# A change to a kernel

A Trainium2 kernel in Tile. Each change is traced through the code before it is run; then its result is given, and at the end why.

## The inputs

From the reference program:

~~~python
D_MODEL = 1024
BATCH = 1
SEQ = 256
DEPTH = 2
GRID_W = 64
CTX_LEN = 256
BRANCH_W = 512
N_BRANCH = 3
ATT_HEADS = 4
ATT_DH = 64
ATT_DV = 2 * ATT_DH
ATT_QK = ATT_HEADS * 2 * ATT_DH
Q_BLOCK = 128
ROPE_BASE = 10000.0
LRU_BLOCKS = 8
LRU_BS = BRANCH_W // LRU_BLOCKS
LRU_C = 8.0
CONV_W = 4
SSD_HEADDIM = 64
SSD_HEADS = BRANCH_W // SSD_HEADDIM
SSD_GROUPS = 2
SSD_HPG = SSD_HEADS // SSD_GROUPS
SSD_STATE = 128
SSD_CHUNK = 128
SSD_XBC = BRANCH_W + 2 * SSD_GROUPS * SSD_STATE
N_DIR = 2
N_EXPERTS = 64
TOP_K = 8
N_GROUPS = 8
TOPK_GROUPS = 4
EXPERT_F = 256
SHARED_F = 256
ROUTED_SCALE = 2.5
MOE_BLOCK = 128
DN_ALPHA = (2 * DEPTH) ** 0.25
DN_BETA = (8 * DEPTH) ** -0.25
LN_EPS = 1e-5
RMS_EPS = 1e-6
IN_WIDTHS = (ATT_QK, ATT_QK, ATT_HEADS * ATT_DV,
             BRANCH_W, BRANCH_W,
             BRANCH_W, SSD_XBC, N_DIR * SSD_HEADS,
             N_BRANCH * D_MODEL)
IN_SPLITS = tuple(int(s) for s in np.cumsum(IN_WIDTHS)[:-1])
IN_TOTAL = int(sum(IN_WIDTHS))
~~~

The reference program's inputs, by name, type and shape:

~~~text
x: float32 [1, 256, 1024]
c: float32 [1, 1024]
ctx: float32 [1, 256, 1024]
c_ctx: float32 [1024]
w_mod: float32 [2, 1024, 6144]
b_mod: float32 [2, 6144]
w_in: float32 [2, 1024, 7184]
lam_q: float32 [2, 2, 64]
lam_k: float32 [2, 2, 64]
attn_norm_g: float32 [2, 4, 128]
lru_conv_w: float32 [2, 4, 512]
lru_conv_b: float32 [2, 512]
lru_wa: float32 [2, 2, 8, 64, 64]
lru_ba: float32 [2, 2, 512]
lru_wi: float32 [2, 2, 8, 64, 64]
lru_bi: float32 [2, 2, 512]
lru_lambda: float32 [2, 2, 512]
ssd_conv_w: float32 [2, 4, 1024]
ssd_conv_b: float32 [2, 1024]
ssd_dt_bias: float32 [2, 2, 8]
ssd_a_log: float32 [2, 2, 8]
ssd_d: float32 [2, 8]
ssd_norm_g: float32 [2, 512]
w_branch: float32 [2, 3, 512, 1024]
w_out: float32 [2, 1024, 1024]
ln1_g: float32 [2, 1024]
ln1_b: float32 [2, 1024]
w_router: float32 [2, 1024, 64]
router_bias: float32 [2, 64]
w_up: float32 [2, 64, 1024, 512]
w_down: float32 [2, 64, 256, 1024]
ws_up: float32 [2, 1024, 512]
ws_down: float32 [2, 256, 1024]
ln2_g: float32 [2, 1024]
ln2_b: float32 [2, 1024]
~~~

## The kernel

This version passes the check below. Parts that the changes do not touch are left out, as marked.

~~~python
import math
from contextlib import ExitStack
import concourse.bass as bass
import concourse.tile as tile
from concourse import mybir
from concourse._compat import with_exitstack
from concourse.masks import make_identity
F32 = mybir.dt.float32
F32R = mybir.dt.float32r
I32 = mybir.dt.int32
AF = mybir.ActivationFunctionType
OP = mybir.AluOpType
AX = mybir.AxisListType
DEBUG = False
STOP = ""
P = 128
D = 1024
KD = D // P
SEQ = 256
CTX = 256
T = SEQ + CTX
DEPTH = 2
NE = 64
TOPK = 8
ALPHA = (2 * DEPTH) ** 0.25
LN_EPS = 1e-5
RMS_EPS = 1e-6
ROUTED = 2.5
C_Q, C_K, C_V, C_LX, C_LG, C_Z, C_XBC, C_DT, C_G = 0, 512, 1024, 1536, 2048, 2560, 3072, 4096, 4112
BIG = 1.0e30
SLOTS = {n: i for i, n in enumerate(
    ("H0", "H1", "L0", "L1", "WR0", "WR1", "WH0", "WH1", "WL0", "WL1", "WM", "XA", "XB", "U",
     "Q", "K", "V", "YD", "M0", "M1"))}
SWAP = {0: 14, 1: 15, 2: 16, 3: 17, 14: 0, 15: 1, 16: 2, 17: 3}
FIXED = 3
OVER = (0, -1)
CAPS = (((11, 128), (19, 104), (27, 88), (35, 80), (42, 72)), ((7, 128), (14, 96)))
EXTRA = ({}, {3: 64})
STEP_US = (2.3, 2.0)
def row_bc(ap, n, offset=0):
    return bass.AP(tensor=ap.tensor, offset=ap.offset + offset, ap=[[0, P], [1, n]])
def fold(ap, shape):
    if len(shape) == 2:
        return ap.rearrange("p (a b) -> p a b", a=shape[0])
    if len(shape) == 3:
        return ap.rearrange("p (a b c) -> p a b c", a=shape[0], b=shape[1])
    return ap
class Cells:
    def __init__(self, pool, name, n, size):
        self.pool, self.name, self.size, self.cur = pool, name, size, [None] * n
    def get(self, i, dt):
        if self.cur[i] is None or self.cur[i][1] is not dt:
            name = f"{self.name}{i}"
            self.cur[i] = (self.pool.tile([P, self.size], dt, name=name, tag=name), dt)
        return self.cur[i][0]
    def __getitem__(self, i):
        if isinstance(i, slice):
            return [self.get(j, F32) for j in range(i.start, i.stop)]
        return self.get(i, F32)
class Side:
    def __init__(self):
        self.q, self.credit, self.step = [], 0.0, 2.3
        self.slow, self.slow_credit, self.slow_step = None, 0.0, 9.0
    def add(self, g):
        self.q.append(g)
        return g
    def one(self):
        g = self.q.pop(0)
        try:
            next(g)
        except StopIteration:
            return
        self.q.append(g)
    def pump(self, us):
        self.slow_credit += us
        if self.slow is not None and self.slow_credit >= self.slow_step:
            self.slow_credit -= self.slow_step
            if next(self.slow, 0) == 0:
                self.slow = None
        self.credit += us
        while self.credit >= self.step:
            self.credit -= self.step
            if self.q:
                self.one()
    def need(self, *gens):
        while any(g in self.q for g in gens):
            for g in gens:
                if g in self.q:
                    try:
                        next(g)
                    except StopIteration:
                        self.q.remove(g)
    def finish(self):
        while self.slow is not None:
            if next(self.slow, 0) == 0:
                self.slow = None
            if self.q:
                self.one()
        while self.q:
            self.one()
@with_exitstack
def tile_kernel(ctx: ExitStack, tc: tile.TileContext, A: dict, out: bass.AP):
    nc = tc.nc
    V, S, G, PE, SP = nc.vector, nc.scalar, nc.gpsimd, nc.tensor, nc.sync
    def ddump(name, shape):
        return nc.dram_tensor("dbg_" + name, shape, F32, kind="ExternalOutput").ap() if DEBUG else None
    dram = ctx.enter_context(tc.tile_pool(name="dram", bufs=1, space=bass.MemoryType.DRAM))
    big = ctx.enter_context(tc.tile_pool(name="big", bufs=1))
    cp = ctx.enter_context(tc.tile_pool(name="cp", bufs=1))
    wk = ctx.enter_context(tc.tile_pool(name="wk", bufs=2))
    ps = ctx.enter_context(tc.tile_pool(name="ps", bufs=1, space=bass.MemoryType.PSUM))
    slots = Cells(big, "s", len(SLOTS), 2048)
    tt = Cells(big, "t", 13, 512)
    tms = [big.tile([P, 512], F32, name=f"tm{i}") for i in range(3)]
    banks = {"mm": [ps.tile([P, 512], F32, name=f"mm{i}") for i in range(2)],
             "sd": [ps.tile([P, 512], F32, name=f"sd{i}") for i in range(4)],
             "tr": [ps.tile([P, 512], F32, name=f"tr{i}") for i in range(2)]}
    turn = {"mm": 0, "sd": 0, "tr": 0, "tm": 0}
    def bank(k):
        b = banks[k][turn[k] % len(banks[k])]
        turn[k] += 1
        return b
    def tmp():
        turn["tm"] += 1
        return tms[turn["tm"] % 3]
    def view(t, off, shape):
        n = 1
        for s in shape:
            n *= s
        return fold(t[:, off:off + n], shape)
    def slot(l, name, shape, dt=F32, off=0):
        i = SLOTS[name]
        return view(slots.get(SWAP.get(i, i) if l else i, dt), off, shape)
    ident = cp.tile([P, P], F32, name="ident")
    make_identity(nc, ident)
    ones = cp.tile([P, P], F32, name="ones")
    V.memset(ones, 1.0)
    col_i = cp.tile([P, 256], F32, name="col_i")
    G.iota(col_i, pattern=[[1, 256]], base=0, channel_multiplier=0, allow_small_or_imprecise_dtypes=True)
    row_i = cp.tile([P, 1], F32, name="row_i")
    G.iota(row_i, pattern=[[0, 1]], base=0, channel_multiplier=1, allow_small_or_imprecise_dtypes=True)
    m_le, m_ge, m_gt, m_lt = [cp.tile([P, P], F32, name=f"mask{i}") for i in range(4)]
    for m, op in ((m_le, OP.is_ge), (m_ge, OP.is_le), (m_gt, OP.is_lt), (m_lt, OP.is_gt)):
        V.tensor_scalar(m, col_i[:, :P], row_i, None, op0=op)
    rowtok = cp.tile([P, 4], F32, name="rowtok")
    G.iota(rowtok, pattern=[[P, 4]], base=1, channel_multiplier=1, allow_small_or_imprecise_dtypes=True)
    tri8 = cp.tile([P, 8, 8], F32, name="tri8")
    G.iota(tri8, pattern=[[-1, 8], [1, 8]], base=0, channel_multiplier=0, allow_small_or_imprecise_dtypes=True)
    V.tensor_scalar(tri8, tri8, 0.0, None, op0=OP.is_lt)
    mhalf = cp.tile([P, 2], F32, name="mhalf")
    V.memset(mhalf, -0.5)
    pick = cp.tile([P, 16], F32, name="pick")
    V.tensor_reduce(pick, ident.rearrange("p (j m) -> p m j", m=32)[:, 0:16, :], axis=AX.X, op=OP.add)
    def rsqrt_small(o, i, scale, eps, n):
        V.tensor_scalar(o, i, scale, eps, op0=OP.mult, op1=OP.add)
        G.tensor_tensor(o, o, mhalf[:, :n], op=OP.pow)
    def row_loads(srcs, tile_, eng):
        o = 0
        for a in srcs:
            eng.dma_start(tile_[o:o + a.shape[0], :], a)
            o += a.shape[0]
        return o
    def turn_rows(rows, n, name):
        p = bank("tr")
        PE.transpose(p[:, :n], rows[:n, :], ident[:n, :n])
        t = cp.tile([P, n], F32, name=name)
        V.tensor_copy(t, p[:, :n])
        return t
# ... lines 169 to 171 left out
        V.tensor_tensor(e, e, i, op=OP.min)
        S.activation(e, e, AF.Exp)
        V.tensor_scalar(w, e, 2.0, None, op0=OP.add)
# ... lines 175 to 182 left out
        V.scalar_tensor_tensor(o, i, 0.0, e, op0=OP.max, op1=OP.add)
# ... lines 184 to 186 left out
    modc = [cp.tile([P, 48, 2], F32, name=f"modc{l}") for l in range(DEPTH)]
# ... lines 188 to 190 left out
    sT = cp.tile([P, KD, 32], F32, name="sT")
    V.memset(sT, 0.0)
    def mod_load(lc, w):
        l, c = lc
        SP.dma_start(w, A["w_mod"][l, :, c * 256:(c + 1) * 256].rearrange("(k p) f -> p k f", p=P))
    def mod_rows(w):
        p = bank("tr")
        for k in range(KD):
            j = k % 4
            PE.matmul(p[32 * j:32 * j + 32, :256], sT[:, k, :], w[:, k, :], start=k < 4, stop=k >= 4,
                      tile_position=(0, 32 * j))
        rows = wk.tile([P, 256], F32, name="mrows", tag="ra")
        S.activation(rows, p[:, :256], AF.Copy)
        return rows
    def mod_cols(lc, rows):
        l, c = lc
        p = bank("tr")
        for j in range(2):
            PE.matmul(p[:, 2 * j:2 * j + 2], rows[:, j * P:(j + 1) * P], pick[:, 0:2], start=True, stop=True)
        V.scalar_tensor_tensor(modc[l][:, 2 * c:2 * c + 2, :], p[:, :4].rearrange("p (j s) -> p j s", s=2),
                               1.0 if c // 4 in (1, 4) else 0.0,
                               bm[l][:, 2 * c:2 * c + 2, None].to_broadcast([P, 2, 2]), op0=OP.add, op1=OP.add)
# ... lines 213 to 227 left out
    def mod_row(dst, l, which, s):
        for h in range(2):
            p = bank("tr")
            for k in range(4):
                PE.transpose(p[:, k * P:(k + 1) * P],
                             modc[l][:, which * 8 + h * 4 + k, s:s + 1].to_broadcast([P, P]), ident)
            S.activation(dst[:, h * 512:(h + 1) * 512], p, AF.Copy)
            yield
# ... lines 236 to 250 left out
    sg0 = wk.tile([P, 16], F32, name="sg0", bufs=1)
# ... lines 252 to 255 left out
    rope = cp.tile([P, 2, 64], F32, name="rope")
    nsin = cp.tile([P, 2, 32], F32, name="nsin")
    LP = [None, None]
    def params(l, eng):
        q = {}
        rows = wk.tile([P, P], F32, name="rows", bufs=1)
# ... lines 262 to 277 left out
        sm = cp.tile([P, 40], F32, name=f"sm{l}")
# ... lines 279 to 282 left out
        lqm = wk.tile([P, 2], F32, name="ls", bufs=1)
# ... lines 284 to 308 left out
        spt = wk.tile([P, 32], F32, name="spt", bufs=1)
        neg = spt[:, 24:32]
        V.tensor_scalar(neg, pc[:, 36:44], -1.0, None, op0=OP.mult)
        nl = cp.tile([P, 2, 8], F32, name=f"nl{l}")
# ... lines 313 to 319 left out
        nlam = cp.tile([P, 1], F32, name=f"nlam{l}")
# ... lines 321 to 326 left out
    def hT_views(l):
        hi = [slot(l, n, (4, T), F32R) for n in ("H0", "H1")]
        lo = [slot(l, n, (4, T), F32R) for n in ("L0", "L1")]
        return lambda s, k: (hi, lo)[s][k // 4][:, k % 4, :]
    side = Side()
    state = {}
    dt = cp.tile([P, 4, 16], F32, name="dt")
    av = cp.tile([P, 4, 16], F32, name="av")
    dec = cp.tile([P, 4, 6, 8], F32, name="dec")
    class Main:
        def __init__(self, l, cols):
            self.l, self.cols, self.hl, self.raw, self.nl, self.ns = l, cols, {}, {}, 0, 0
        def load(self, upto):
            while self.nl < min(upto + 1, len(self.cols)):
                i = self.nl
                w = slot(self.l, f"WR{i % 2}", (KD, 256))
                c0 = self.cols[i]
                SP.dma_start(w, A["w_in"][self.l, :, c0:c0 + 256].rearrange("(k p) f -> p k f", p=P))
                self.raw[i] = w
                self.nl += 1
        def split(self, upto):
            while self.ns < min(upto + 1, len(self.cols)):
                i = self.ns
                w = self.raw.pop(i)
                hi = slot(self.l, f"WH{i % 2}", (KD, 256), F32R)
                lo = slot(self.l, f"WL{i % 2}", (KD, 256), F32R)
                for k in (0, 4):
                    S.activation(hi[:, k:k + 4, :], w[:, k:k + 4, :], AF.Copy)
                    V.tensor_sub(lo[:, k:k + 4, :], w[:, k:k + 4, :], hi[:, k:k + 4, :].bitcast(F32))
                self.hl[i] = (hi, lo)
                self.ns += 1
                self.load(self.ns + 1)
        def start(self):
            self.load(1)
        def next(self, i):
            self.split(i + 1)
            return self.hl.pop(i)
    def mixer(l, main, order, hT, pre, late):
        last = l == DEPTH - 1
        prm = LP[l]
        nb = 2 if last else 4
        TL = nb * P
        dts = view(tt[11], 0, (4, 16))
        masks = ((m_le, m_gt), (m_ge, m_lt))
        xA, xB = slot(l, "XA", (4, T)), slot(l, "XB", (4, T))
        u = slot(l, "U", (4, T))
        qT, kT, vt = slot(l, "Q", (4, TL)), slot(l, "K", (4, T)), slot(l, "V", (4, 512))
        yd = slot(l, "YD", (nb, 512))
        mgs = [slot(l, n, (4, TL)) for n in ("M0", "M1")]
        mg = lambda j: mgs[j // 4][:, j % 4, :]
        ya, yb, yc = [slot(l, n, (4, TL)) for n in ("XA", "U", "XB")]
        bd = slot(l, "M1", (2, 2, 256), off=1024)
        for i, nm in enumerate(("lru_wa", "lru_wi")):
            for d in range(2):
                src = A[nm][l, d].rearrange("(c two) k j -> two k c j", two=2)
                for h in range(2):
                    SP.dma_start(bd[h * 64:(h + 1) * 64, i, d, :].rearrange("p (c j) -> p c j", c=4), src[h])
        def xt(n):
            return xA[:, n, :] if n < 4 else xB[:, n - 4, :]
        def feat(w, j, n, p=None):
            p = bank("mm")
            c = slice(j * P, (j + 1) * P)
            for k in range(KD):
                PE.matmul(p[:, :n], w[0][:, k, c], hT(0, k)[:, :n], start=k == 0, stop=False)
                PE.matmul(p[:, :n], w[0][:, k, c], hT(1, k)[:, :n], start=False, stop=False)
                PE.matmul(p[:, :n], w[1][:, k, c], hT(0, k)[:, :n], start=False, stop=k == KD - 1)
            return p
        def tok(w, b, n=256):
            p = bank("mm")
            c = slice(b * P, (b + 1) * P)
            for k in range(KD):
                PE.matmul(p[:, :n], hT(0, k)[:, c], w[0][:, k, :n], start=k == 0, stop=False)
                PE.matmul(p[:, :n], hT(0, k)[:, c], w[1][:, k, :n], start=False, stop=False)
                PE.matmul(p[:, :n], hT(1, k)[:, c], w[0][:, k, :n], start=False, stop=k == KD - 1)
            return p
        def conv(o, p, cw, cb, n):
            S.activation(o, p, AF.Identity, bias=cb[:, n:n + 1], scale=cw[:, 2, n:n + 1])
            ov = o.rearrange("p (s t) -> p s t", s=2)
            pv = p.rearrange("p (s t) -> p s t", s=2)
            for j in (0, 1, 3):
                d = j - 2
                lo, hi = max(0, -d), 256 - max(0, d)
                V.scalar_tensor_tensor(ov[:, :, lo:hi], pv[:, :, lo + d:hi + d], cw[:, j, n:n + 1],
                                       ov[:, :, lo:hi], op0=OP.mult, op1=OP.add)
        def h8(ap):
            return ap.rearrange("p (h q) -> p h q", h=8)
        gt = [slot(l, "M0", (4, 512))[:, i, :] for i in range(4)] + [slot(l, "M1", (4, 512))[:, i, :] for i in range(2)]
        def lru_unit(n):
            for d in range(2):
# ... lines 416 to 441 left out
        def lru():
            for n in range(4):
                while n == 2 and "lx" not in state:
                    yield
                yield from lru_unit(n)
# ... lines 447 to 449 left out
        def ssd_block(b):
# ... lines 451 to 463 left out
            bt = wk.tile([P, 256], F32, name="bt", tag="rb", bufs=1)
# ... lines 465 to 505 left out
            for g in range(2):
                for d in range(2):
                    E = ams[2 * g + d]
# ... lines 509 to 520 left out
        def ssd_carry(d, b, s):
            t = tt[10 + d]
            V.tensor_mul(h8(t), h8(s), dec[:, b, 3 * d + 2, :, None].to_broadcast([P, 8, 64]))
            G.tensor_tensor(stt[d][b], stt[d][b], t, op=OP.add)
            return stt[d][b]
        def ssd_off(d, b):
            if b >= nb:
                return
            tk = slice(b * P, (b + 1) * P)
            p = bank("sd")
            for g in range(2):
                PE.matmul(p[:, g * 256:(g + 1) * 256], xt(6 + g)[:, tk], Sin[d][b][:, g * 256:(g + 1) * 256],
                          start=True, stop=True)
            t = tt[10 + d]
            V.tensor_mul(h8(t), h8(p), dec[:, b, 3 * d, :, None].to_broadcast([P, 8, 64]))
            G.tensor_tensor(yd[:, b, :], yd[:, b, :], t, op=OP.add)
# ... lines 537 to 562 left out
        def ssd_norm(b):
            tk = slice(b * P, (b + 1) * P)
            ss = wk.tile([P, 2], F32, name="ss", bufs=5)
# ... lines 566 to 580 left out
        def att_unit(h, b, e):
# ... lines 582 to 584 left out
            nm = wk.tile([P, 2], F32, name="nm", bufs=5)
            dn = wk.tile([P, 2], F32, name="dn", bufs=5)
# ... lines 587 to 612 left out
            ss = wk.tile([P, 1], F32, name="ass", bufs=5)
# ... lines 614 to 622 left out
        def att_worker(w):
            while units or "qkv" not in state:
                if not units:
                    yield
                    continue
                h, b = units.pop(0)
                yield from att_unit(h, b, tt[2 * w:2 * w + 2])
        wb = {}
        def load_wb(i):
            br, jq = divmod(i, 4)
            if i >= 12:
                return
            wb[i] = []
            for h in range(2):
                t = view(tt[9 + 2 * (i % 2) + h], 0, (2, 256))
                br_ = (1, 2, 0)[br]
                SP.dma_start(t, A["w_branch"][l, br_, h * 256:(h + 1) * 256, jq * 256:(jq + 1) * 256]
                             .rearrange("(k p) f -> p k f", p=P))
                wb[i].append(t)
        nw = TL / 512 * 5.2
        state.clear()
        LN = {}
        pend = []
        def flush():
            while pend:
                dst, r = pend.pop(0)
                pt = bank("tr")
                for h in range(2):
                    PE.transpose(pt[:, h * P:(h + 1) * P], r[:, h * P:(h + 1) * P], ident)
                V.tensor_copy(dst, pt[:, :256].rearrange("p (h t) -> p h t", h=2))
        for i, (kind, arg) in enumerate(order):
            w = main.next(i)
            if kind == "lx":
                for j in range(2):
                    n = 2 * arg + j
                    p = feat(w, j, T)
                    conv(u[:, n, :], p, prm["lcw"], prm["lcb"], n)
                    side.pump(5.2)
                if arg == 0:
                    g_lru = side.add(lru())
                else:
                    state["lx"] = 1
            elif kind == "xbc":
                if arg == 0:
                    wd = view(tt[8], 0, (KD, 32))
                    V.memset(wd, 0.0)
                    SP.dma_start(wd[:, :, :16], A["w_in"][l, :, C_DT:C_DT + 16].rearrange("(k p) f -> p k f", p=P))
                for j in range(2):
                    n = 2 * arg + j
                    p = feat(w, j, T)
                    conv(xt(n), p, prm["scw"], prm["scb"], n)
                    sg = tmp()
                    S.activation(sg, xt(n), AF.Sigmoid)
                    G.tensor_tensor(xt(n), xt(n), sg, op=OP.mult)
                    side.pump(5.2)
                if arg == 1:
                    p = bank("sd")
                    for q in range(2):
                        for k in range(KD):
                            c = 32 * (k % 4)
                            PE.matmul(p[c:c + 32, :], wd[:, k, :], hT(q, k).bitcast(F32), start=q == 0 and k < 4,
                                      stop=q == 1 and k >= 4, tile_position=(0, c))
                    S.activation(tt[9], p, AF.Copy)
                if arg == 2:
                    p = bank("sd")
                    for b in range(4):
                        PE.matmul(p[:, b * 16:(b + 1) * 16], tt[9][:, b * P:(b + 1) * P], pick, start=True, stop=True)
                    V.tensor_add(dts, p[:, :64].rearrange("p (b h) -> p b h", b=4),
                                 prm["dtb"][:, None, :].to_broadcast([P, 4, 16]))
                if arg == 3:
                    g_ssd = side.add(ssd())
            elif kind in "qk":
                if late and kind == "k" and arg == 0:
                    side.add(late)
                dst = (qT if kind == "q" else kT)[:, 2 * arg:2 * arg + 2, :]
# ... lines 698 to 713 left out
            elif kind == "v":
                for b in range(4):
                    p = tok(w, b)
                    S.activation(vt[:, b, arg * 256:(arg + 1) * 256], p[:, :256], AF.Copy)
                    flush()
                    side.pump(2.6)
                units += [(2 * arg + h, b) for b in range(nb) for h in range(2)]
                if arg == 1:
                    state["qkv"] = 1
            elif kind == "lg":
                side.need(g_lru)
                for j in range(2):
                    n = 2 * arg + j
                    p = feat(w, j, TL)
                    gl = tmp()
                    S.activation(gl[:, :TL], p[:, :TL], AF.Gelu_apprx_tanh)
                    G.tensor_tensor(yb[:, n, :], yb[:, n, :], gl[:, :TL], op=OP.mult)
                    side.pump(nw)
            elif kind == "z":
                side.need(g_ssd)
                for b in range(nb):
                    p = tok(w, b)[:, :256]
                    c = slice(arg * 256, (arg + 1) * 256)
                    z = tmp()
                    S.activation(z[:, :256], p, AF.Sigmoid)
                    V.tensor_mul(z[:, :256], z[:, :256], p)
                    G.tensor_tensor(yd[:, b, c], yd[:, b, c], z[:, :256], op=OP.mult)
                    if arg == 1:
                        LN.setdefault("norm", []).append(side.add(ssd_norm(b)))
                    side.pump(2.6)
            else:
                br, jq = arg
                ib = 4 * (1, 2, 0).index(br) + jq
                if ib == 0:
# ... lines 748 to 753 left out
                    side.need(*LN["att"])
                    pre()
                load_wb(ib + 1)
                y = (ya, yb, yc)[br]
                for jj in range(2):
                    j = jq * 2 + jj
                    p = feat(w, jj, TL)
                    g = tmp()
                    S.activation(g[:, :TL], p[:, :TL], AF.Sigmoid)
                    p2 = bank("mm")
                    for k in range(4):
                        PE.matmul(p2[:, :TL], wb[ib][k // 2][:, k % 2, jj * P:(jj + 1) * P], y[:, k, :],
                                  start=k == 0, stop=k == 3)
                    if br == 1:
                        V.tensor_mul(mg(j), g[:, :TL], p2[:, :TL])
                    else:
                        V.tensor_mul(g[:, :TL], g[:, :TL], p2[:, :TL])
                        G.tensor_tensor(mg(j), mg(j), g[:, :TL], op=OP.add)
                    side.pump(nw * 1.65)
        side.finish()
        if DEBUG:
            for nm, y in (("ya", ya), ("yb", yb), ("yc", yc)):
                o = ddump(nm + "T" + str(l), [512, TL])
                SP.dma_start(o.rearrange("(n p) t -> p n t", p=P), y)
        return mg
    def normalize(halves, mrow, xres, t):
        for h in range(2):
            c = slice(h * 512, (h + 1) * 512)
            V.tensor_mul(t[:, c], halves[h], mrow[:, c])
        st = wk.tile([P, 2, 6], F32, name="ln_st")
        for h in range(2):
            c = slice(h * 512, (h + 1) * 512)
            V.scalar_tensor_tensor(t[:, c], xres[h], ALPHA, t[:, c], op0=OP.mult, op1=OP.add)
            V.bn_stats(st[:, h, :], t[:, c])
        mv = wk.tile([P, 4], F32, name="ln_mv")
        V.bn_aggr(mv[:, 0:2], st.rearrange("p a b -> p (a b)"))
        rsqrt_small(mv[:, 2:3], mv[:, 1:2], 1.0, LN_EPS, 1)
        return mv
    def layer_norm(o, halves, mrow, xres, grow, brow, t):
        mv = normalize(halves, mrow, xres, t)
        V.scalar_tensor_tensor(t, t, mv[:, 0:1], grow, op0=OP.subtract, op1=OP.mult)
        V.scalar_tensor_tensor(o, t, mv[:, 2:3], brow, op0=OP.mult, op1=OP.add)
    def rows_dma(dst, ap):
        SP.dma_start(dst, row_bc(ap, D))
    def sublayer2(l, mg, R):
        last = l == DEPTH - 1
        nb = 2 if last else 4
        TL = nb * P
        xr = lambda b: slot(l, f"H{b // 2}", (2, D))[:, b % 2, :]
        h2 = [slot(l, ("L0", "L1")[i], (4, TL)) if not last else slot(l, "H1", (4, TL), off=1024 * i) for i in range(2)]
        h2T = lambda k: h2[k // 4][:, k % 4, :]
        h2d = dram.tile([TL, D], F32, name=f"h2d{l}")
        accs = [] if last else [dram.tile([TL + P, D], F32, name=f"acc{i}") for i in range(2)]
        ring = ["WL0", "Q", "K", "V", "YD", "M0", "M1", "WH0", "WH1", "WR0", "WR1", "WL1"]
        if last:
            ring.insert(1, "L0")
        def load(name, src, shape):
            w = slot(l, name, shape)
            SP.dma_start(w, src.rearrange("(k p) f -> p k f", p=P))
            return w
# ... lines 814 to 817 left out
        valw = view(tt[11], 0, (NE, nb, 2))
        wr = view(tt[8], 0, (KD, NE))
        SP.dma_start(wr, A["w_router"][l].rearrange("(k p) e -> p k e", p=P))
        rb = wk.tile([P, 256], F32, name="rbias", tag="rb", bufs=1)[:, :NE]
# ... lines 822 to 824 left out
        shw = []
        if not last:
            z = tt[2]
            V.memset(z, 0.0)
            for h in range(2):
                c = slice(h * 512, (h + 1) * 512)
                SP.dma_start(accs[1][:, c].rearrange("(b p) d -> p b d", p=P), z[:, None, :].to_broadcast([P, nb + 1, 512]))
                SP.dma_start(accs[0][TL:, c], z)
        hvs = {}
        def w_out(b):
            hv = hvs[b] = []
            for h in range(2):
                SP.dma_start(xres[b % 2][h], xd[b][:, h * 512:(h + 1) * 512])
            for h in range(2):
                p = bank("mm")
                for q in range(2):
                    for k in range(KD):
                        PE.matmul(p[:, q * 256:(q + 1) * 256], mg(k)[:, b * P:(b + 1) * P], R["wo"][2 * h + q][:, k, :],
                                  start=k == 0, stop=k == KD - 1)
                hv.append(p)
        def norm1(b):
            layer_norm(xr(b), hvs.pop(b), R["m2"][b // 2], xres[b % 2], R["g1"], R["b1"], tln[b % 2])
            t = tln[b % 2]
            G.tensor_tensor(t, xr(b), R["m4"][b // 2], op=OP.mult)
            G.tensor_tensor(t, t, R["m3"][b // 2], op=OP.add)
            SP.dma_start(h2d[b * P:(b + 1) * P, :], t)
# ... lines 851 to 864 left out
        def router(b):
            p = bank("tr")
            for k in range(KD):
                PE.matmul(p[:, :NE], h2T(k)[:, b * P:(b + 1) * P], wr[:, k, :], start=k == 0, stop=k == KD - 1)
            S.activation(sc[:, b, :], p[:, :NE], AF.Sigmoid)
        def route(b0):
# ... lines 871 to 878 left out
            gs = wk.tile([P, n, 8], F32, name="gs", bufs=1)
# ... lines 880 to 888 left out
            gm = wk.tile([P, n, 8], F32, name="gm", bufs=1)
# ... lines 890 to 896 left out
            t8 = wk.tile([P, n, 8], F32, name="t8", bufs=1)
# ... lines 898 to 902 left out
        def places(b0):
# ... lines 904 to 910 left out
            wsum = wk.tile([P, n], F32, name="wsum", bufs=1)
# ... lines 912 to 919 left out
        def swiglu_act(p, n=P):
            a = tmp()
            S.activation(a[:n, :256], p[:n, :256], AF.Sigmoid)
            V.tensor_mul(a[:n, :256], a[:n, :256], p[:n, :256])
            V.tensor_mul(a[:n, :256], a[:n, :256], p[:n, 256:])
            return a
        def act_T(a, kind, n=P):
            p = bank(kind)
            for j in range(2):
                PE.transpose(p[:, j * P:j * P + n], a[:n, j * P:(j + 1) * P], ident[:n, :n])
            return p
        def shared_up(b):
            p = acc_ps[2 + b] if last else bank("sd")
            for k in range(KD):
                PE.matmul(p, h2T(k)[:, b * P:(b + 1) * P], shw[k // 4][:, k % 4, :], start=k == 0, stop=k == KD - 1)
            return swiglu_act(p)
        def shared_down(b, a):
            p = act_T(a, "tr")
            S.activation(a[:, 256:], p[:, :256], AF.Copy)
            aT = a[:, 256:].rearrange("p (k n) -> p k n", k=2)
            for h in range(2):
                p = acc_ps[2 * b + h] if last else bank("sd")
                for k in range(2):
                    PE.matmul(p, aT[:, k, :], shw[2][:, k, h * 512:(h + 1) * 512], start=k == 0, stop=k == 1 and not last)
                if not last:
                    y = tt[6 + h]
                    S.activation(y, p, AF.Copy)
                    SP.dma_start(accs[0][b * P:(b + 1) * P, h * 512:(h + 1) * 512], y)
# ... lines 948 to 966 left out
        NUN = len(units)
# ... lines 968 to 997 left out
        def used():
            i = pos[1]
            pos[1] += 1
            done.update(c for c in stages[i] if until[c] == i)
            fill()
# ... lines 1003 to 1108 left out
        trash = cp.tile([P, 1], F32, name=f"trash{l}")
# ... lines 1110 to 1117 left out
        def halves(t):
            R = units[t][2]
            return [(r, slice(R * i, R * i + R), (0, R * i) if len(units[t][0]) > 1 else None) for i, r in enumerate(units[t][0])]
        def select(t, n, mms):
# ... lines 1122 to 1125 left out
            tr_ = wk.tile([P, 1], F32, name="ixt", bufs=2)
            si = wk.tile([P, 1], I32, name="si", bufs=8)
            wc = wk.tile([P, 1], F32, name="wc", bufs=8)
# ... lines 1129 to 1132 left out
            if len(mms) > 1 and not last:
# ... lines 1134 to 1137 left out
                si2 = wk.tile([P, 1], I32, name="si2", bufs=4)
# ... lines 1139 to 1141 left out
            if last:
                tk = wk.tile([P, 1], F32, name="tkc", bufs=8)
                V.tensor_scalar(tk[:n], p[:n, 0:1], -1.0, None, op0=OP.add)
                toks[t] = tk
        def gather(t, X, n):
            G.indirect_dma_start(out=X[:n, :], out_offset=None, in_=h2d[:, :],
                                 in_offset=bass.IndirectOffsetOnAxis(ap=idx[t][0][:n, :1], axis=0),
                                 bounds_check=TL - 1, oob_is_err=False)
        def one_hot(t):
            OH = view(tt[(8, 6)[t % 2]], 0, (nb, P))
            rk, base, R = units[t]
            if len(rk) > 1:
                V.tensor_tensor(OH.rearrange("p b (i n) -> p b i n", i=2),
                                col_i[:, None, None, :R].to_broadcast([P, nb, 2, R]),
                                posm[:, rk[0]:rk[0] + 2, :].rearrange("p i b -> p b i")[:, :, :, None]
                                .to_broadcast([P, nb, 2, R]), op=OP.is_equal)
            else:
                V.tensor_tensor(OH[:, :, :R], col_i[:, None, base:base + R].to_broadcast([P, nb, R]),
                                posm[:, rk[0], :, None].to_broadcast([P, nb, R]), op=OP.is_equal)
            return OH
        def pick_tokens(t, OH):
            select(t, rows(t), [(rs, OH, valw[:, r], tp) for r, rs, tp in halves(t)])
            gather(t, Xb[t % len(Xb)], rows(t))
        XT = lambda t, h: view(tt[2 * (t % 2) + h], 0, (4, P))
        def turn_x(t, h):
            X, n = Xb[t % len(Xb)], rows(t)
            p = bank("tr")
            for k in range(4):
                PE.transpose(p[:, k * P:k * P + n], X[:n, (4 * h + k) * P:(4 * h + k + 1) * P], ident[:n, :n])
            pv = p.rearrange("p (k n) -> p k n", k=4)[:, :, :n]
            if h:
                V.tensor_copy(XT(t, h)[:, :, :n], pv)
            else:
                S.activation(XT(t, h)[:, :, :n], pv, AF.Copy)
        def up(t, p):
            for k in range(KD):
                for r, rs, tp in halves(t):
                    PE.matmul(p[rs, :], XT(t, k // 4)[:, k % 4, rs], W[r, k // 4][:, k % 4, :], start=k == 0,
                              stop=k == KD - 1, tile_position=tp)
            used()
        def turn_a(t):
            a, n = acts[t], rows(t)
            p = act_T(a, "tr" if last else "sd", n)
            acts[t] = fold(a[:, 256:], (2, P))
            S.activation(acts[t][:, :, :n], fold(p[:, :256], (2, P))[:, :, :n], AF.Copy)
        def down(t, h, p):
            a = acts[t]
            for k in range(2):
                for r, rs, tp in halves(t):
                    PE.matmul(p[rs, :], a[:, k, rs], W[r, 2][:, k, h * 512:(h + 1) * 512], start=k == 0, stop=k == 1,
                              tile_position=tp)
            if h:
                used()
        turn["acc"] = 0
        def scatter(y, si, rs):
            G.indirect_dma_start(out=accs[turn["acc"] % 2][:, :],
                                 out_offset=bass.IndirectOffsetOnAxis(ap=si[:rs.stop - rs.start, :1], axis=0),
                                 in_=y[rs, :], in_offset=None, bounds_check=TL + P - 1, oob_is_err=True, compute_op=OP.add)
            turn["acc"] += 1
# ... lines 1201 to 1214 left out
        def down_split(t):
            wc, n = wcs.pop(t), rows(t)
            for h in range(2):
                c = slice(h * 512, (h + 1) * 512)
                p = bank("mm")
                down(t, h, p)
                S.activation(ysp[0][:n, c], p[:n, :], AF.Copy, scale=wc[:n])
                V.scalar_tensor_tensor(ysp[1][:n, c], p[:n, :], wc[:n], ysp[0][:n, c].bitcast(F32), op0=OP.mult,
                                       op1=OP.subtract)
            acts.pop(t)
        def spread(t):
            s = wk.tile([P, 256], F32R, name="sprd", tag="rb", bufs=1)
            n = rows(t)
            V.tensor_scalar(s[:n], col_i[:n], toks.pop(t)[:n], None, op0=OP.is_equal)
            return s
        def combine(t, s, stop=False):
            n = rows(t)
            for b in range(2):
                for h in range(2):
                    c = slice(h * 512, (h + 1) * 512)
                    for q in range(2):
                        PE.matmul(acc_ps[2 * b + h], s[:n, b * P:(b + 1) * P], ysp[q][:n, c], start=False,
                                  stop=stop and q == 1)
        def overflow(t):
            live = {ring[chunks.index(c) % len(ring)] for c in W if c not in done}
            spare = [n for n in ring if n not in live]
            X1, y = [Xb[(NUN + i) % len(Xb)] for i in range(2)]
            nu = nc.values_load(eui[0:1, 2 * nu_max:2 * nu_max + 1], min_val=0, max_val=nu_max)
            with tc.For_i(0, nu) as i:
                r = nc.values_load(eui[0:1, bass.ds(i, 1)], min_val=0, max_val=NE - 1)
                e = nc.values_load(eui[0:1, bass.ds(i + nu_max, 1)], min_val=0, max_val=NE - 1)
                wu = [slot(l, n, (4, 512)) for n in spare[:2]]
                wd = slot(l, spare[2], (2, D))
                for h in range(2):
                    SP.dma_start(wu[h], A["w_up"][l, bass.ds(e, 1), h * 512:(h + 1) * 512, :]
                                 .rearrange("o (k p) f -> p (o k) f", p=P))
                SP.dma_start(wd, A["w_down"][l, bass.ds(e, 1)].rearrange("o (k p) f -> p (o k) f", p=P))
                pcol = wk.tile([P, nb, 1], F32, name="pcol", bufs=1)
                V.tensor_copy(pcol, posm[:, bass.ds(r, 1), :].rearrange("p o b -> p b o"))
                bse = wk.tile([P, 1], F32, name="bse", bufs=1)
                V.tensor_copy(bse, eu[:, bass.ds(i, 1)])
                V.tensor_scalar(pcol, pcol, bse, None, op0=OP.subtract)
                vw = wk.tile([P, nb, 2], F32, name="vw", bufs=1)
                V.tensor_copy(vw, valw[:, bass.ds(r, 1), :, :].rearrange("p o b c -> p (o b) c"))
                OH = view(tt[8], 0, (nb, P))
                V.tensor_tensor(OH, col_i[:, None, :P].to_broadcast([P, nb, P]), pcol.to_broadcast([P, nb, P]),
                                op=OP.is_equal)
                select(NUN, P, [(slice(0, P), OH, vw, None)])
                gather(NUN, X1, P)
                xt_ = [XT(t, h) for h in range(2)]
                for h in range(2):
                    p = bank("tr")
                    for k in range(4):
                        PE.transpose(p[:, k * P:(k + 1) * P], X1[:, (4 * h + k) * P:(4 * h + k + 1) * P], ident)
                    S.activation(xt_[h], p.rearrange("p (k n) -> p k n", k=4), AF.Copy)
                p = bank("mm")
                for k in range(KD):
                    PE.matmul(p, xt_[k // 4][:, k % 4, :], wu[k // 4][:, k % 4, :], start=k == 0, stop=k == KD - 1)
                a = swiglu_act(p)
                p = act_T(a, "tr")
                S.activation(a[:, 256:], p[:, :256], AF.Copy)
                aT = fold(a[:, 256:], (2, P))
                if last:
                    sv = tt[9][:, :256]
                    V.tensor_scalar(sv, col_i, toks[NUN], None, op0=OP.is_equal)
                for h in range(2):
                    c = slice(h * 512, (h + 1) * 512)
                    p = bank("mm")
                    for k in range(2):
                        PE.matmul(p, aT[:, k, :], wd[:, k, c], start=k == 0, stop=k == 1)
                    S.activation(y[:, c], p, AF.Copy, scale=wcs[NUN])
                    if last:
                        for b in range(2):
                            PE.matmul(acc_ps[2 * b + h], sv[:, b * P:(b + 1) * P], y[:, c], start=False, stop=False)
                if not last:
                    G.indirect_dma_start(out=accs[0][:, :],
                                         out_offset=bass.IndirectOffsetOnAxis(ap=idx[NUN][0][:, :1], axis=0),
                                         in_=y, in_offset=None, bounds_check=TL + P - 1, oob_is_err=True,
                                         compute_op=OP.add)
        PF = len(Xb) - 1
# ... lines 1295 to 1304 left out
        for t in range(NUN + 1):
            OH = None
# ... lines 1307 to 1313 left out
            if t + PF < NUN:
                OH = one_hot(t + PF)
            if t < NUN:
                p = bank("mm")
                up(t, p)
                acts[t] = swiglu_act(p, rows(t))
            if not last:
                if t:
                    down_scatter(t - 1)
                else:
                    used()
                if t + 1 < NUN:
                    turn_x(t + 1, 0)
                    turn_x(t + 1, 1)
                if OH is not None:
                    pick_tokens(t + PF, OH)
                if t < NUN:
                    turn_a(t)
            else:
                if t + 1 < NUN:
                    turn_x(t + 1, 0)
                if t and t < NUN:
                    combine(t - 1, s)
                if t < NUN:
                    turn_a(t)
                if OH is not None:
                    pick_tokens(t + PF, OH)
            if t == OVER[l] + NUN:
                overflow(t)
            if t == 4:
                overflow_tables()
            if t == 10:
                fin = fin_rows(l)
            if fin and t > 10 and t % 2:
                next(fin, None)
        if last:
            combine(NUN - 1, s, True)
        return xr, accs, acc_ps
    FR = {}
    def fin_rows(l):
        last = l == DEPTH - 1
# ... lines 1355 to 1378 left out
            def rows():
                for s in range(nst):
                    yield from mod_row(m2[s], l, 2, s)
            side.add(rows())
        return go
    def late_rows(l):
        nst = 1 if l == DEPTH - 1 else 2
        R["m4"] = [slot(l, "WH0", (2, D))[:, i, :] for i in range(nst)]
        R["m3"] = [slot(l, "WH1", (2, D))[:, i, :] for i in range(nst)]
        for s in range(nst):
            for which, dst in ((4, R["m4"][s]), (3, R["m3"][s])):
                for _ in mod_row(dst, l, which, s):
                    pass
    R = {}
    CO = {"lx": (C_LX, 256), "xbc": (C_XBC, 256), "q": (C_Q, 256), "k": (C_K, 256), "v": (C_V, 256),
# ... lines 1394 to 1400 left out
    mains = [Main(l, cols) for l in range(DEPTH)]
# ... lines 1402 to 1404 left out
    hT = hT_views(0)
    xb, xf = [None] * KD, [None] * KD
    def x_turn(k):
        xb[k] = bank("sd")
        for b in range(4):
            PE.transpose(xb[k][:, b * P:(b + 1) * P], x0[b][:, k * P:(k + 1) * P], ident)
    def x_mod(k):
        f = xf[k] = tmp()
        S.activation(f[:, :SEQ], xb[k][:, :SEQ], AF.Identity, bias=modc[0][:, k, 0:1], scale=modc[0][:, 8 + k, 0:1])
        V.tensor_scalar(f[:, SEQ:], xb[k][:, SEQ:], modc[0][:, 8 + k, 1:2], modc[0][:, k, 1:2], op0=OP.mult, op1=OP.add)
    def x_split(k):
        S.activation(hT(0, k), xf[k], AF.Copy)
        V.tensor_sub(hT(1, k), xf[k], hT(0, k).bitcast(F32))
# ... lines 1418 to 1437 left out
    for l in range(DEPTH):
        last = l == DEPTH - 1
        nb = 2 if last else 4
        side.step = STEP_US[l]
        mg = mixer(l, mains[l], order, hT, before_merge(l), pg1 if l == 0 else None)
        if STOP == f"mix{l}":
            return
        late_rows(l)
        if not last:
            mul, add = modc[1][:, 8:16, :], modc[1][:, 0:8, :]
            t = view(tt[12], 0, (KD, 2))
            V.tensor_mul(t, mul, LP[1]["lb"][:, :, None].to_broadcast([P, KD, 2]))
            V.tensor_add(add, add, t)
            V.tensor_mul(mul, mul, LP[1]["lg"][:, :, None].to_broadcast([P, KD, 2]))
        xr, accs, acc_ps = sublayer2(l, mg, R)
        if STOP == f"moe{l}":
# ... lines 1454 to 1457 left out
                x_ = xr(b)
                layer_norm(x_, acc_ps[2 * b:2 * b + 2], FR["m5"][0], [x_[:, :512], x_[:, 512:]], FR["g2"], FR["b2"], tln[b])
                SP.dma_start(out.rearrange("o (b p) d -> p (o b) d", p=P)[:, b, :], x_)
            continue
        xsd = dram.tile([SEQ, D], F32, name="xsd")
        hT = hT_views(1)
        a01 = [[slot(l, n, (2, D))[:, i, :] for i in range(2)] for n in ("U", "WM", "M0", "M1")]
        for b in range(nb):
            for i in range(2):
                SP.dma_start(a01[b][i], accs[i][b * P:(b + 1) * P, :])
            if b == 1:
                mains[1].start()
        def norm_rows(b):
            a, x_ = a01[b], xr(b)
            G.tensor_tensor(a[0], a[0], a[1], op=OP.add)
            mv = normalize([a[0][:, :512], a[0][:, 512:]], FR["m5"][b // 2], [x_[:, :512], x_[:, 512:]], a[0])
            V.tensor_scalar(x_, a[0], mv[:, 0:1], mv[:, 2:3], op0=OP.subtract, op1=OP.mult)
        def norm_turn(b):
            x_, s = xr(b), b // 2
            for h in range(2):
                p = bank("tr")
                for k in range(4):
                    PE.transpose(p[:, k * P:(k + 1) * P], x_[:, (4 * h + k) * P:(4 * h + k + 1) * P], ident)
                f = tmp()
                for k in range(4):
                    kk = 4 * h + k
                    S.activation(f[:, k * P:(k + 1) * P], p[:, k * P:(k + 1) * P], AF.Identity,
                                 bias=modc[1][:, kk, s:s + 1], scale=modc[1][:, 8 + kk, s:s + 1])
                fv = f.rearrange("p (k n) -> p k n", k=4)
                tk = slice(b * P, (b + 1) * P)
                hi = slot(1, f"H{h}", (4, T), F32R)[:, :, tk]
                lo = slot(1, f"L{h}", (4, T), F32R)[:, :, tk]
                S.activation(hi, fv, AF.Copy)
                (G if h == 0 else V).tensor_tensor(lo, fv, hi.bitcast(F32), op=OP.subtract)
        for b in range(nb + 1):
            if b < nb:
                norm_rows(b)
            if b == 3:
                mains[1].split(0)
            if b:
                norm_turn(b - 1)
        for b in range(2):
            x_ = xr(b)
            G.tensor_tensor(x_, x_, FR["g2"], op=OP.mult)
            G.tensor_tensor(x_, x_, FR["b2"], op=OP.add)
            SP.dma_start(xsd[b * P:(b + 1) * P, :], x_)
        xd = [xsd[b * P:(b + 1) * P, :] for b in range(2)]
_INS = ["x", "c", "ctx", "c_ctx", "w_mod", "b_mod", "w_in", "lam_q", "lam_k", "attn_norm_g",
# ... lines 1506 to 1509 left out
_OUTS = [((1, SEQ, D), "float32")]
def _rope_table():
    import numpy as np
    t = np.arange(SEQ)
    inv = (10000.0 ** (-np.arange(16, dtype=np.float32) / np.float32(16))).astype(np.float32)
    ang = np.concatenate([(t // 64).astype(np.float32)[:, None] * inv,
                          (t % 64).astype(np.float32)[:, None] * inv], axis=-1)
    return np.concatenate([np.cos(ang), np.sin(ang)], axis=-1).astype(np.float32)
def kernel(**inputs):
# ... lines 1519 to 1525 left out
    for name in _INS + ["c_rope"]:
        a = _rope_table() if name == "c_rope" else _np.ascontiguousarray(inputs[name])
        arrays[f"in_{name}_dram"] = a
        A[name] = nc.dram_tensor(f"in_{name}_dram", a.shape, _mybir.dt.from_np(a.dtype), kind="ExternalInput").ap()
    shape, dtype = _OUTS[0]
    out = nc.dram_tensor("out_0_dram", shape, _mybir.dt.from_np(_np.dtype(dtype)), kind="ExternalOutput").ap()
# ... lines 1532 to 1536 left out
~~~

## The check

Each version is built for the chip and then run in the instruction-level simulator with its race detector on. The run must end, and the outputs must be finite and agree with the reference within bounds. A version can fail by a data race, a semaphore race, a deadlock, NaN or inf, wrong values, a read of memory that it has not written, or a refusal by the build. The simulator fills memory that was never written with NaN and refuses most reads of bytes that still belong to an earlier tile. Tile gives a tile its slot at its first write; tiles of one tag take their slots in the order in which the code first writes them, while other ready work may be reordered; a deadlock over slots is found when the kernel is built.

## Change 1, to the kernel above

~~~diff
--- before.py
+++ after.py
@@ -31,7 +31,7 @@
 SLOTS = {n: i for i, n in enumerate(
     ("H0", "H1", "L0", "L1", "WR0", "WR1", "WH0", "WH1", "WL0", "WL1", "WM", "XA", "XB", "U",
      "Q", "K", "V", "YD", "M0", "M1"))}
-SWAP = {0: 14, 1: 15, 2: 16, 3: 17, 14: 0, 15: 1, 16: 2, 17: 3}
+SWAP = {0: 14, 1: 15, 2: 16, 3: 17, 4: 18, 5: 19, 14: 0, 15: 1, 16: 2, 17: 3, 18: 4, 19: 5}
 FIXED = 3
 OVER = (0, -1)
 CAPS = (((11, 128), (19, 104), (27, 88), (35, 80), (42, 72)), ((7, 128), (14, 96)))
@@ -361,6 +361,13 @@
         def next(self, i):
             self.split(i + 1)
             return self.hl.pop(i)
+    def feat(hT, w, j, t0, t1, p):
+        c = slice(j * P, (j + 1) * P)
+        for k in range(KD):
+            PE.matmul(p[:, t0:t1], w[0][:, k, c], hT(0, k)[:, t0:t1], start=k == 0, stop=False)
+            PE.matmul(p[:, t0:t1], w[0][:, k, c], hT(1, k)[:, t0:t1], start=False, stop=False)
+            PE.matmul(p[:, t0:t1], w[1][:, k, c], hT(0, k)[:, t0:t1], start=False, stop=k == KD - 1)
+        return p
     def mixer(l, main, order, hT, pre, late):
         last = l == DEPTH - 1
         prm = LP[l]
@@ -383,14 +390,6 @@
                     SP.dma_start(bd[h * 64:(h + 1) * 64, i, d, :].rearrange("p (c j) -> p c j", c=4), src[h])
         def xt(n):
             return xA[:, n, :] if n < 4 else xB[:, n - 4, :]
-        def feat(w, j, n, p=None):
-            p = bank("mm")
-            c = slice(j * P, (j + 1) * P)
-            for k in range(KD):
-                PE.matmul(p[:, :n], w[0][:, k, c], hT(0, k)[:, :n], start=k == 0, stop=False)
-                PE.matmul(p[:, :n], w[0][:, k, c], hT(1, k)[:, :n], start=False, stop=False)
-                PE.matmul(p[:, :n], w[1][:, k, c], hT(0, k)[:, :n], start=False, stop=k == KD - 1)
-            return p
         def tok(w, b, n=256):
             p = bank("mm")
             c = slice(b * P, (b + 1) * P)
@@ -640,7 +639,8 @@
                              .rearrange("(k p) f -> p k f", p=P))
                 wb[i].append(t)
         nw = TL / 512 * 5.2
-        state.clear()
+        state.pop("lx", 0)
+        state.pop("qkv", 0)
         LN = {}
         pend = []
         def flush():
@@ -655,7 +655,7 @@
             if kind == "lx":
                 for j in range(2):
                     n = 2 * arg + j
-                    p = feat(w, j, T)
+                    p = feat(hT, w, j, 0, T, bank("mm"))
                     conv(u[:, n, :], p, prm["lcw"], prm["lcb"], n)
                     side.pump(5.2)
                 if arg == 0:
@@ -669,7 +669,8 @@
                     SP.dma_start(wd[:, :, :16], A["w_in"][l, :, C_DT:C_DT + 16].rearrange("(k p) f -> p k f", p=P))
                 for j in range(2):
                     n = 2 * arg + j
-                    p = feat(w, j, T)
+                    begun = state.pop((arg, j), None)
+                    p = feat(hT, w, j, SEQ, T, begun) if begun else feat(hT, w, j, 0, T, bank("mm"))
                     conv(xt(n), p, prm["scw"], prm["scb"], n)
                     sg = tmp()
                     S.activation(sg, xt(n), AF.Sigmoid)
@@ -724,7 +725,7 @@
                 side.need(g_lru)
                 for j in range(2):
                     n = 2 * arg + j
-                    p = feat(w, j, TL)
+                    p = feat(hT, w, j, 0, TL, bank("mm"))
                     gl = tmp()
                     S.activation(gl[:, :TL], p[:, :TL], AF.Gelu_apprx_tanh)
                     G.tensor_tensor(yb[:, n, :], yb[:, n, :], gl[:, :TL], op=OP.mult)
@@ -757,7 +758,7 @@
                 y = (ya, yb, yc)[br]
                 for jj in range(2):
                     j = jq * 2 + jj
-                    p = feat(w, jj, TL)
+                    p = feat(hT, w, jj, 0, TL, bank("mm"))
                     g = tmp()
                     S.activation(g[:, :TL], p[:, :TL], AF.Sigmoid)
                     p2 = bank("mm")
@@ -804,7 +805,7 @@
         h2T = lambda k: h2[k // 4][:, k % 4, :]
         h2d = dram.tile([TL, D], F32, name=f"h2d{l}")
         accs = [] if last else [dram.tile([TL + P, D], F32, name=f"acc{i}") for i in range(2)]
-        ring = ["WL0", "Q", "K", "V", "YD", "M0", "M1", "WH0", "WH1", "WR0", "WR1", "WL1"]
+        ring = ["WL0", "Q", "K", "V", "YD", "M0", "M1", "WH0", "WH1", "WL1", "WR0", "WR1"]
         if last:
             ring.insert(1, "L0")
         def load(name, src, shape):
@@ -1237,7 +1238,7 @@
                                   stop=stop and q == 1)
         def overflow(t):
             live = {ring[chunks.index(c) % len(ring)] for c in W if c not in done}
-            spare = [n for n in ring if n not in live]
+            spare = [n for n in ring if n not in live and n in ("Q", "K", "V", "YD", "WR0", "WR1")]
             X1, y = [Xb[(NUN + i) % len(Xb)] for i in range(2)]
             nu = nc.values_load(eui[0:1, 2 * nu_max:2 * nu_max + 1], min_val=0, max_val=nu_max)
             with tc.For_i(0, nu) as i:
@@ -1338,6 +1339,9 @@
                     turn_a(t)
                 if OH is not None:
                     pick_tokens(t + PF, OH)
+            if t == NUN and not last:
+                mains[1].start()
+                mains[1].split(1)
             if t == OVER[l] + NUN:
                 overflow(t)
             if t == 4:
@@ -1461,15 +1465,13 @@
             continue
         xsd = dram.tile([SEQ, D], F32, name="xsd")
         hT = hT_views(1)
-        a01 = [[slot(l, n, (2, D))[:, i, :] for i in range(2)] for n in ("U", "WM", "M0", "M1")]
+        a01 = [[slot(l, n, (2, D))[:, i, :] for i in range(2)] for n in ("U", "WM", "WR0", "WR1")]
         for b in range(nb):
             for i in range(2):
                 SP.dma_start(a01[b][i], accs[i][b * P:(b + 1) * P, :])
-            if b == 1:
-                mains[1].start()
         def norm_rows(b):
             a, x_ = a01[b], xr(b)
-            G.tensor_tensor(a[0], a[0], a[1], op=OP.add)
+            (G if b else V).tensor_tensor(a[0], a[0], a[1], op=OP.add)
             mv = normalize([a[0][:, :512], a[0][:, 512:]], FR["m5"][b // 2], [x_[:, :512], x_[:, 512:]], a[0])
             V.tensor_scalar(x_, a[0], mv[:, 0:1], mv[:, 2:3], op0=OP.subtract, op1=OP.mult)
         def norm_turn(b):
@@ -1488,14 +1490,16 @@
                 hi = slot(1, f"H{h}", (4, T), F32R)[:, :, tk]
                 lo = slot(1, f"L{h}", (4, T), F32R)[:, :, tk]
                 S.activation(hi, fv, AF.Copy)
-                (G if h == 0 else V).tensor_tensor(lo, fv, hi.bitcast(F32), op=OP.subtract)
+                V.tensor_sub(lo, fv, hi.bitcast(F32))
         for b in range(nb + 1):
             if b < nb:
                 norm_rows(b)
-            if b == 3:
-                mains[1].split(0)
             if b:
                 norm_turn(b - 1)
+            if b == 2:
+                for i in range(2):
+                    for j in range(2):
+                        state[i, j] = feat(hT, mains[1].hl[i], j, 0, SEQ, bank("sd"))
         for b in range(2):
             x_ = xr(b)
             G.tensor_tensor(x_, x_, FR["g2"], op=OP.mult)
~~~

### Trace

1. The diff, hunk by hunk.
- `SWAP` gains 4↔18 and 5↔19: in layer 1, WR0/WR1 use cells 18/19 and M0/M1 use cells 4/5.
- `feat` moves out of `mixer` and takes `hT`, `t0:t1` and the PSUM bank `p`.
- `state.clear()` becomes two pops.
- Four printed `feat` calls are rewritten; the xbc call may resume a bank from `state`.
- `ring` order: WL1 now comes before WR0, WR1.
- `spare` is limited to Q, K, V, YD, WR0, WR1.
- At `t == NUN` of layer 0: `mains[1].start()` and `split(1)`, touching cells 18, 19 and WH0/WH1/WL0/WL1 (6 to 9).
- `a01` uses U, WM, WR0, WR1 (cells 13, 10, 4, 5); the old `start()` and `split(0)` go.
- The add in `norm_rows(0)` and the `lo` subtraction move to V.
- At `b == 2`: four half-`feat` groups into the four "sd" banks.

2. Does a call with the old `feat` signature remain? The printed calls are lx, xbc, lg and the merge, all rewritten. The qk body (lines 698 to 713) is left out; it is followed by `flush` transposing `r` into `dst`, and the diff has no hunk there, so no printed line shows a stale call.

3. Early weight load. `overflow(t)` for layer 0 runs at `t == OVER[0] + NUN = NUN`, after the new lines. `start()` calls `load(1)`: weight 0 into cell 18, weight 1 into cell 19. `split(1)`, i=0: reads cell 18, writes cells 6 and 8 as F32R, then `load(2)` puts weight 2 into cell 18. i=1: writes cells 7 and 9, then `load(3)` puts weight 3 into cell 19. Are these cells still needed by experts? At `t == NUN`, `down_scatter(NUN-1)` is traced earlier in the same trip, and `turn_x`, `pick_tokens`, `turn_a` are all guarded off. Cells 18/19 keep their F32 tile, so the DMA is a write after read on one tile that Tile tracks. Cells 6 to 9 change dtype, so `Cells.get` makes a new tile of the same tag, which gets the slot once the old readers are released. `R["m4"]`, `R["m3"]` in WH0/WH1 are last read in `norm1`, long before.

4. Can `overflow` clobber them? Layer 0: `spare` holds only cells 14 to 17, 4 and 5, none of 6 to 9, 18, 19. At `t == NUN` only the last unit's down chunk, in WR1, is not in `done`, so `spare[:3]` is Q, K, V. Layer 1: `overflow` runs at `NUN-1`, after `up(NUN-1)`; three spare names are needed out of six. Live chunks are then the down weights of the last unit or two, up to two experts each, so a few at most; `fill` and `chunks` are left out. The ring in layer 1 maps to distinct cells: WL0 8, L0 16, Q..YD 0 to 3, M0/M1 4/5, WH 6/7, WL1 9, WR 18/19.

5. `a01`. With `l = 0`, WR0/WR1 are cells 4/5, where the old names M0/M1 would have overwritten weights 2 and 3. Each `a01[b][i]` is written by its DMA before `norm_rows(b)` reads it. Layer 1 first writes cells 4/5 in `mixer(1)`: `bd` at `slot(1,"M1")`, offset 1024 of cell 5, the same F32 tile, traced after `norm_rows(3)`, so the order comes from tile access history. `V.tensor_tensor(a[0], a[0], a[1])` is SBUF to SBUF, both inputs from partition 0: legal. `V.tensor_sub(lo, fv, hi.bitcast(F32))` writes an F32R tile from V, both inputs starting at partition 0, within that engine's reach.

6. Are the inputs of the half groups written? Loop: b=0 `norm_rows(0)`; b=1 `norm_rows(1)`, `norm_turn(0)`; b=2 `norm_rows(2)`, `norm_turn(1)`, then the feats. Tokens 0:256 of H0, H1, L0, L1 (cells 14 to 17 in layer 1) are written by `norm_turn(0)` and `(1)` for both h. `hT_views(1)` took the F32R tiles of those cells, and `slot(1,"H{h}",…,F32R)` returns the same tiles. `mains[1].hl[0]`, `hl[1]` exist from step 3. In `mixer(1)`, `next(0)` calls `split(1)`, a no-op with `ns == 2`, and pops `hl[0]`; `next(1)` splits weight 2 from cell 18 into cells 6/8 after all traced readers of weight 0, then loads weight 4 into cell 18.

7. The second `start` in one bank. Half one writes columns 0:256 with `start` at k=0 and ends its 24 matmuls. Half two writes columns 256:512 with `start=k == 0`. The Trainium skill, "PSUM — Partial Sum Buffer", states that `first_mm` clears the written bits of the bank but not the data, and warns against two groups open at once. The first group is finished here and never accumulates again, so its sums stay readable for `conv`. The `if begun` test is applied to a tile object; `state.pop` returns the bank tile itself.

8. Does anything else take an "sd" bank in between? Four `bank("sd")` calls cover all four banks, say sd(a) to sd(a+3) for (0,0), (0,1), (1,0), (1,1). `norm_turn(2)`, `(3)` use "tr". In `mixer(1)`, xbc arg 0 consumes (0,0), (0,1); arg 1 consumes (1,0), (1,1); only then `if arg == 1: p = bank("sd")` takes sd(a), already read by `conv`. `side.pump` during these trips runs only what is queued: `side.finish()` emptied it in layer 0, `ssd` is added at arg 3, `late` is None for layer 1, and `mod_row` uses "tr". `lru` is added only with lx.

9. The keys. `state[i, j]` holds the product with weight i of `cols`, and the xbc branch pops `(arg, j)`. This is right only if `order` begins with ("xbc",0), ("xbc",1). `order` is in lines 1394 to 1400, left out. Printed code that bears on it: `wd` sits in `tt[8]`, `dts` in `tt[11]`, and `ssd` is the long chain started at xbc 3; nothing printed puts lx first. The `CO` dict lists lx first, but it is a lookup by name. `state.pop("lx", 0)` and `pop("qkv", 0)` remove the only two string keys that printed lines set, so `lru` and `att_worker` start layer 1 clean.

10. Slots and space. No tile or tag is added, so SBUF and PSUM totals stand. The new F32R tiles in cells 6 to 9 are first written before the `For_i` and read after it; no instruction inside the loop asks for those tags, which rules out a slot cycle there. `fin_rows` is left out; the slots of `FR` are not visible, and the printed lines show no overlap with cells 4 to 9, 18, 19. The ring reorder changes only which slot a chunk takes; `mg` in M0/M1 keeps its ring position.

11. Weighing. No printed line leads to a failure. Remaining possibilities, in order: the xbc-first assumption of step 9 (wrong values), a slot used by left-out code among the swapped cells in layer 1, and a short `spare` in layer 1. The riskiest new access is the resumed write into a held "sd" bank, closed by `if arg == 1: p = bank("sd")` standing after both `conv` reads and by the first group being complete. The version is expected to pass.

Verdict before the run: it passes the check (chance of passing: 66 in 100).

### Result

The version passed the check.

## Why change 1 passed

A near version deadlocked:

~~~text
DeadlockException: Deadlock detected!
Tile s8_8109 (needed by I-8069, BassTileLoopBlock from kernel.py::1244) is waiting for a slot of tag 's8' (without tag= or offset=, a tile's tag is its name) of pool 'big' (bufs=1); all of that tag's slots are held by s8_8042.
If the tiles on a line above must be live at the same time, raise bufs= for their tag or give some of them another tag.
  line 1536, in kernel: with _tile.TileContext(nc) as tc, tc.manual_schedule():
~~~

From that version to this one:

~~~diff
--- before.py
+++ after.py
@@ -1239,5 +1239,5 @@
         def overflow(t):
             live = {ring[chunks.index(c) % len(ring)] for c in W if c not in done}
-            spare = [n for n in ring if n not in live]
+            spare = [n for n in ring if n not in live and n in ("Q", "K", "V", "YD", "WR0", "WR1")]
             X1, y = [Xb[(NUN + i) % len(Xb)] for i in range(2)]
             nu = nc.values_load(eui[0:1, 2 * nu_max:2 * nu_max + 1], min_val=0, max_val=nu_max)
~~~

The early `mains[1].split(1)` writes layer 1's split weights as F32R tiles into WH0, WH1, WL0 and WL1 (cells 6 to 9), just before `overflow(t)`. The rule comes from the code and the message: `big` has `bufs=1`, `Cells.get` makes a new tile of the same tag when the dtype changes, and that tile waits until the holder's last reader is done.

In the near version `spare` follows `ring`, whose first name is "WL0", cell 8, tag `s8`. `wu = [slot(l, n, (4, 512)) for n in spare[:2]]` asks for F32 inside `For_i`, which makes a new tile, `s8_8109`, needed by the loop block I-8069. The holder `s8_8042` is the `lo` half of weight 0, the last tile of tag `s8` that the code makes before the loop: `split(1)` makes it and `overflow(t)` follows directly. Its readers are the `feat` matmuls, which need `hT`. `hT` is built from `accs[0]`, which the loop's scatter writes. The loop therefore waits for a release that depends on the loop. The build found the cycle, so no program was produced.

The line that holds is `n in ("Q", "K", "V", "YD", "WR0", "WR1")`. In layer 0 these are cells 14 to 17, 4 and 5, clear of cells 6 to 9 and of the raw weights in 18 and 19. In the original kernel the first split came after the loop, so WL0 was free. The pass is a simulator result; the chip is not run.

The trace in hindsight. The forecast was right. Steps 4 and 10 decided it: `spare` excludes cells 6 to 9, 18 and 19, and nothing printed in the loop asks for those tags. Step 11 ranked the resumed "sd" bank as the riskiest access; the near version broke at `spare` instead. Steps 2, 4 (which chunks are done, the count of live chunks), 9 (`order`) and 10 (`fin_rows`) rested on left-out lines. For the check's inputs, the pass settles three doubts: the xbc-first order, a clash in the swapped cells, and a short `spare` in layer 1.

To carry over. When a prefetch moves ahead of a loop that borrows "free" slots by name, list the tags that the prefetch now holds across the loop. Check that the loop allocates no new tile of such a `bufs=1` tag, including one created by a dtype change.
